# A change to a kernel

A Trainium2 kernel in raw Bass. Each change is traced through the code before it is run; then its result is given, and at the end why.

## The inputs

From the reference program:

~~~python
D_MODEL = 2048
BATCH = 1
SEQ = 256
DEPTH = 1
MIX_WIDTH = D_MODEL
DIFF_WIDTH = MIX_WIDTH // 2
MLA_WIDTH = MIX_WIDTH - DIFF_WIDTH
DH_DIFF = 64
DV_DIFF = 2 * DH_DIFF
H_DIFF = DIFF_WIDTH // DV_DIFF
QK_NOPE = 128
QK_ROPE = 64
QK_HEAD = QK_NOPE + QK_ROPE
V_MLA = 128
H_MLA = MLA_WIDTH // V_MLA
Q_LORA = 512
KV_LORA = 256
ROPE_THETA = 10000.0
D_FF = ((8 * D_MODEL + 3 * 256 - 1) // (3 * 256)) * 256
REL_BUCKETS = 32
REL_MAX_DIST = 128
Q_BLOCK = 128
EPS = 1e-6
Q_DIFF_COLS = H_DIFF * 2 * DH_DIFF
K_DIFF_COLS = H_DIFF * 2 * DH_DIFF
V_DIFF_COLS = H_DIFF * DV_DIFF
IN_COLS = Q_DIFF_COLS + K_DIFF_COLS + V_DIFF_COLS + Q_LORA + KV_LORA + QK_ROPE
MIX_WIDTH_2 = D_MODEL
GROUP_WIDTH = MIX_WIDTH_2 // 4
HEAD_DIM = 128
N_HEADS_PER_MIXER = GROUP_WIDTH // HEAD_DIM
CHUNK = 128
SHORT_CONV = 3
CONFORMER_CONV = 31
POOL_WINDOWS = (2, 4, 8, 16)
POOL_GROUP = GROUP_WIDTH // len(POOL_WINDOWS)
D_FF_2 = ((8 * D_MODEL // 3 + 255) // 256) * 256
PLE_DIM = 256
def setup_inputs(seed=0):
    out = dict(first_inputs(seed))
    for name, value in second_inputs(seed + 1).items():
        if name != "x":
            out[name + "_2"] = value
    return out
def setup_inputs(seed=0):
    import zlib
    import numpy as np
    out = dict(_drawn_inputs(seed))
    spreads = {}
    factors = {'g_norm1': 8.0,
     'g_q_diff': 8.0,
     'g_k_diff': 8.0,
     'lambda_vecs': 8.0,
     'g_subln': 24.021,
     'g_q_a': 8.0,
     'g_kv_a': 8.0,
     'g_q_mla': 8.0,
     'g_k_mla': 8.0,
     'g_norm2': 7.48,
     'sgu_ln_g_2': 49.6,
     'sgu_ln_b_2': 200.0,
     'sgu_b_2': 37.192,
     'cf_conv_b_2': 86.373,
     'cf_ln_g_2': 200.0,
     'cf_ln_b_2': 200.0,
     'norm_ple_g_2': 200.0,
     'norm_mix_g_2': 5.242,
     'pool_w_2': 3.689,
     'pool_scale_2': 8.0,
     'norm_ffn_g_2': 8.0,
     'p_2': 8.0,
     'w_ple_gate_2': 8.0,
     'w_ple_proj_2': 8.0}
    for name, (base, spread) in spreads.items():
        noise = np.random.default_rng([zlib.crc32(name.encode()), seed]).standard_normal(out[name].shape)
        drawn = base * np.exp(spread * noise) if base else spread * noise
        out[name] = __import__('jax').numpy.asarray(drawn.astype(out[name].dtype))
    for name, factor in factors.items():
        out[name] = (out[name] * factor).astype(out[name].dtype)
    return out
~~~

## The kernel

This version passes the check below. Parts that the changes do not touch are left out, as marked.

~~~python
import math
from contextlib import ExitStack
import concourse.bass as bass
import numpy as np
from concourse import mybir
F32 = mybir.dt.float32
F32R = mybir.dt.float32r
I32 = mybir.dt.int32
ALU = mybir.AluOpType
ACT = mybir.ActivationFunctionType
AX = mybir.AxisListType
P = 128
# ... lines 13 to 15 left out
KT = D // P
NW = 512
PK = 2
UP = KT // PK
DFF = 5632
FFN_STEPS = DFF // NW
# ... lines 22 to 43 left out
    return next(g for g in range(len(ADA_GROUPS)) if n < ADA_FIRST[g + 1])
# ... lines 45 to 69 left out
def stages():
# ... lines 71 to 73 left out
    first, n = {}, 0
    for name, size in sizes:
        first[name] = n
        n += size
    return first, n
FIRST, PIECES = stages()
LO_DVE = FIRST["ffn1"] + AHEAD
LO_MIX, LO_POOL, LO_PLE = FIRST["in2"] + 6, FIRST["ffn2"] + UP, FIRST["ple_g"] + 6
LOW_RANGES = ((LO_DVE, True), (LO_MIX, False), (LO_POOL, True), (LO_PLE, False),
# ... lines 83 to 115 stand in the diff
IN1_WOVEN = 3
IN1_BANKS = (0, 2, 4, 2, 0, 2, 0, 2)
# ... lines 118 to 131 left out
LATE, LATE_TILES = 1, 4
# ... lines 133 to 136 left out
LEAD = 4
# ... lines 138 to 144 left out
    return next((k for k in range(b - 1, -1, -1) if aux_bank(k) == aux_bank(b)), None)
def build(nc, io):
    with ExitStack() as ctx:
# ... lines 148 to 150 left out
        def at(name, kb, shape, dt=F32):
            return nc.alloc_sbuf_tensor_at(name, shape, dt, offset=base + int(kb * 1024))
# ... lines 153 to 157 left out
        fm_hi = at("fm_hi", 68, [P, KT, S], F32R)
        fm_lo = at("fm_lo", 84, [P, KT, S], F32R)
# ... lines 160 to 219 left out
        hid_hi = at("hid_hi", 154, [P, 4, S], F32R)
        hid_lo = at("hid_lo", 158, [P, 4, S], F32R)
        last_hi = at("last_hi", 130, [P, 4, S], F32R)
        last_lo = at("last_lo", 134, [P, 4, S], F32R)
# ... lines 224 to 227 left out
        part = at("part", 16, [P, 2, 4, S])
# ... lines 229 to 245 left out
        emb_raw = [at(f"emb_raw{u}", 146 + 4 * u if u < 2 else 122 + 4 * u, [P, PK, NW]) for u in range(4)]
        emb_w_lo = [at(f"emb_w_lo{u}", 146 + 4 * u if u < 2 else 122 + 4 * u, [P, PK, NW], F32R) for u in range(4)]
        emb_w_hi = [at(f"emb_w_hi{u}", 154 + 4 * u if u < 2 else 130 + 4 * u, [P, PK, NW], F32R) for u in range(4)]
        emb_first = at("emb_first", 162, [P, TT, D])
# ... lines 250 to 261 stand in the diff
            if f is None:
                return w_hi[:, p % SPLIT, :, :]
            k = (p - f) % FFN_HI
            return w_hi[:, (f + k) % SPLIT, :, :] if k < SPLIT else w_hi_more[k - SPLIT][:, :, :]
        emb_kept = nc.dram_tensor("emb_kept", (P, TT, D), F32, kind="Internal").ap()
# ... lines 267 to 269 left out
        ps = ctx.enter_context(nc.psum_tensor("ps", [P, 8, NW], F32))
        raw_landed = [sem(f"raw_landed{i}") for i in range(RAW)]
        hi_ready, lo_ready, pieces_used = sem("hi_ready"), sem("lo_ready"), sem("pieces_used")
# ... lines 273 to 275 left out
        unit_read, down_read = sem("unit_read"), sem("down_read")
# ... lines 277 to 294 left out
        tanh_done, hidden_ready, hidden_turned = sem("tanh_done"), sem("hidden_ready"), sem("hidden_turned")
        hid_hi_ready, hid_lo_ready = sem("hid_hi_ready"), sem("hid_lo_ready")
# ... lines 297 to 309 left out
        form_summed, form_hi, form_lo, form_used = sem("form_summed"), sem("form_hi"), sem("form_lo"), sem("form_used")
        sum_copied, drain_step, drained = sem("sum_copied"), sem("drain_step"), sem("drained")
        gate_read, up_read = sem("gate_read"), sem("up_read")
        mixed_raw, mixed_hi_ready, mixed_lo_ready = sem("mixed_raw"), sem("mixed_hi_ready"), sem("mixed_lo_ready")
# ... lines 314 to 349 left out
        def sp_ffn(sp, piece, name, g_view, u_view, d_view, between=None):
# ... lines 351 to 355 left out
            with sp.Fori(0, FFN_STEPS - 1) as i:
                for m in range(24):
                    p = i * 24 + f + 16 + m
                    slot = (f + 16 + m) % RAW
                    if m < 16:
                        part, j = step_source(m)
# ... lines 362 to 450 left out
        def act_block2(env, operand_hi, squares_x, operand_while):
            act, split, splits, split_body = env
# ... lines 453 to 550 left out
            for u in range(4):
# ... lines 552 to 560 left out
                for t in range(TT):
                    if u == 3 and t == 0:
                        act.wait_ge(first_tile, 2)
                    elif u == 3:
                        act.wait_ge(pieces_used, PIECES)
# ... lines 566 to 571 left out
            def scaled(t, first, end):
                act.activation(result[:, t, first:end], result[:, t, first:end], ACT.Copy, scale=x_rstd[:, t:t + 1]).then_inc(last_act, 1)
# ... lines 574 to 581 left out
        def act_ffn(env, name, done, operand_while):
            act, split, splits, split_body = env
            f = FIRST[name]
            a, before = f + 2 * UP, FFN_STEPS - 1 if done else 0
# ... lines 586 to 591 left out
                last.then_inc(tanh_done, 1)
# ... lines 593 to 642 stand in the diff
                operand_while(p, 2, 8, AUX["ple"], col_b[:, 16:32])
# ... lines 644 to 646 left out
        def _(act):
            def split(p, like, rounds, width=NW):
                slot = like % RAW
                act.wait_ge(raw_landed[slot], rounds)
                if like >= SPLIT:
                    act.wait_ge(pieces_used, p + (hi_free(like) - like))
                act.activation(hi_tile(like)[:, :, 0:width], raw[:, slot, :, 0:width], ACT.Copy).then_inc(hi_ready, 1)
# ... lines 654 to 656 left out
            def split_body(i, a, body, which):
                for m in which:
                    p = a + m
                    split(i * body + p, p, i * (16 * (body // RAW)) + 16 * (p // RAW + 1))
# ... lines 661 to 672 left out
            def squares_x(before, u):
                act.wait_ge(x_cols, before + u + 1)
# ... lines 675 to 746 left out
            for u in range(7):
# ... lines 748 to 752 left out
                dst, n = (q_mla, u) if u < 3 else (kv_mla, u - 3)
# ... lines 754 to 874 left out
        def pool_block2(pool, rests, rest_loop):
# ... lines 876 to 881 left out
            pool.tensor_tensor(mix_lo[:, 4:8, :], part[:, 0, :, :], mix_hi[:, 4:8, :], ALU.subtract).then_inc(part_lo, 1)
            pool_ffn(rests, rest_loop, pool, "ffn2", LO_POOL - FIRST["ffn2"], True)
            rests(FIRST["ple_g"] + AHEAD, LO_PLE)
# ... lines 885 to 897 stand in the diff
        def _(pool):
# ... lines 899 to 940 left out
            def rests(a, b, width=NW):
                for p in range(a, min(b, PIECES)):
                    rest(p, p, width)
            def rest_loop(i, a, body, which):
                for m in which:
                    rest(i * body + a + m, a + m)
# ... lines 947 to 965 left out
        def dve_block2(env):
# ... lines 967 to 978 left out
            def drained(banks):
# ... lines 980 to 1147 left out
            def final_tile(t):
# ... lines 1149 to 1154 left out
                dve.sem_inc(rstd_ready, 1)
# ... lines 1156 to 1159 left out
            for u in range(4):
                cols = slice(u * NW, (u + 1) * NW)
                lows(min(FIRST["ple_g"] + UP * (u + 1) + AHEAD, PIECES))
                for t in range(TT):
# ... lines 1164 to 1166 left out
                    if t == TT - 1:
                        dve.sem_inc(unit_read, 1)
# ... lines 1169 to 1176 left out
                    link(last)
        def dve_ffn(env, name, done, next_gain):
# ... lines 1179 to 1196 stand in the diff
                    for t in range(TT):
                        last = dve.scalar_tensor_tensor(hidden[:, t, :], silu_t[:, t, :], x_gate[:, t:t + 1], up[:, t, :], ALU.mult, ALU.mult)
                else:
                    last = dve.scalar_tensor_tensor(hidden[:, :, :], silu_t[:, :, :], 0.5, up, ALU.mult, ALU.mult)
                last.then_inc(hidden_ready, 1)
            def silu_first():
# ... lines 1203 to 1205 left out
                dve.sem_inc(gate_read, 1)
            def hidden_first():
                dve.wait_ge(pieces_used, a)
                if done:
# ... lines 1210 to 1216 stand in the diff
                dve.wait_ge(gate_read, i + done + 2)
            def silu(i):
# ... lines 1219 to 1233 stand in the diff
                dve.tensor_tensor(sums[:, 2, :], ps[:, 5, :], sums[:, 1, :], ALU.subtract).then_inc(drain_step, 1)
                dve.wait_ge(drain_step, i * 2 + 2 * before + 2)
# ... lines 1236 to 1242 stand in the diff
            def landed(i, m):
                p = a + m
                dve.wait_ge(raw_landed[p % RAW], i * (16 * (24 // RAW)) + 16 * (p // RAW + 1))
            def low(i, m):
# ... lines 1247 to 1289 stand in the diff
                dve.wait_ge(down_read, LEAD + m - 3)
                cols, to = slice(d * NW, (d + 1) * NW), x if done else ungated
                for t in range(TT):
                    last = dve.tensor_tensor(to[:, t, cols], ps[:, 4 + 2 * (d % 2) + t, :], to[:, t, cols], ALU.add)
                last.then_inc(down_read, 1)
            def settle(d):
                cols = slice(d * NW, (d + 1) * NW)
                dve.wait_ge(down_read, LEAD + (FFN_STEPS - 3) * 4 + d + 1)
                link(dve.tensor_tensor(ungated[:, :, cols], ungated[:, :, cols], gate2[:, cols].unsqueeze(1).to_broadcast([P, TT, NW]), ALU.mult))
                link(dve.tensor_tensor(x[:, :, cols], x[:, :, cols], ungated[:, :, cols], ALU.add))
            def gated_add(d, b, n, m):
# ... lines 1301 to 1306 left out
                dve.wait_ge(down_read, LEAD + m - 3)
                for t in range(TT):
                    last = dve.tensor_tensor(x[:, t, cols], ps[:, b + t, :], x[:, t, cols], ALU.add)
                last.then_inc(down_read, 1)
            def add_gated(i, d):
                dve.wait_ge(pieces_used, i * 24 + a + 18 + 2 * d)
                gated_add(d, 4 + 2 * (d % 2), d + 1, i * 4 + 4 * done + d)
            def add_last(d, end):
                m = 4 * (done + FFN_STEPS - 1) + d
                dve.wait_ge(pieces_used, end)
# ... lines 1317 to 1351 stand in the diff
                if d:
                    env["operand_lo"](fm_hi, fm_lo, next_gain, 2 * d, 2 * d - 2)
            env["operand_lo"](fm_hi, fm_lo, next_gain, 8, 6)
        @block.vector
        def _(dve):
            counts = {"step": 0, "aux": 0, "stage": OPERANDS["cq"], "low": LO_MIX}
            def link(ins):
                counts["step"] += 1
                ins.then_inc(step, 1)
                dve.wait_ge(step, counts["step"])
# ... lines 1362 to 1438 left out
            def modulation1(e):
# ... lines 1440 to 1442 left out
                dve.sem_inc(aux_drained, 1)
# ... lines 1444 to 1451 left out
            def h1_lo(k):
                dve.wait_ge(stage_hi, k + 1)
                dve.tensor_tensor(fm_lo[:, 2 * k:2 * k + 2, :], fm_t[:, 2 * k:2 * k + 2, :], fm_hi[:, 2 * k:2 * k + 2, :],
                                  ALU.subtract).then_inc(stage_lo, 1)
# ... lines 1456 to 1458 left out
            def copy_unit(r, end, dst, width=NW, scale=None, bank=None):
                dve.wait_ge(pieces_used, end)
                for t in range(TT):
                    src = ps[:, (2 * (r % 2) if bank is None else bank) + t, 0:width]
                    if scale is None:
                        last = dve.tensor_copy(dst(t), src)
                    else:
                        last = dve.tensor_scalar(dst(t), src, scale[:, t:t + 1], None, ALU.mult)
                last.then_inc(unit_read, 1)
# ... lines 1468 to 1474 stand in the diff
            dve.tensor_copy(c_wide[:, :, :], c_act[:, :].unsqueeze(2).to_broadcast([P, KT, 32])).then_inc(c_ready, 1)
            dve.wait_ge(sumsq_act, 1)
            mean_to_rstd(2, D)
            dve.sem_inc(rstd_ready, 1)
# ... lines 1479 to 1500 left out
            for a in range(2):
                link(dve.scalar_tensor_tensor(lam_junk[:, :], lam_rows[:, 2 * a, :], 1.0, lam_rows[:, 2 * a + 1, :],
                                              ALU.mult, ALU.mult, accum_out=lam[:, 2 + a:3 + a]))
                dve.sem_inc(lam_ready, 1)
# ... lines 1505 to 1735 left out
        def pe_block2(env, counts):
# ... lines 1737 to 1827 left out
            pe.wait_ge(down_read, LEAD + 2 * 4 * FFN_STEPS - 1)
# ... lines 1829 to 1834 left out
        def pe_ffn(env, name, done, units, aux_before, operand_after):
            pe, product = env["pe"], env["product"]
            f = FIRST[name]
            a, before = f + 2 * UP, FFN_STEPS - 1 if done else 0
            def gate_first():
                banks, early = (ps[:, 0, :], ps[:, 1, :]), range(LATE_TILES)
                pe.wait_ge(unit_read, units)
                product(fm_hi, fm_lo, KT, f, banks, NW, f, operand_after, part=early)
                if done:
                    env["turn_x"](4, 3)
# ... lines 1845 to 1851 stand in the diff
                        last = pe.transpose(ps[:, bank + k // 2, k % 2 * S + t * P:k % 2 * S + (t + 1) * P],
                                            hidden[:, t, k * P:(k + 1) * P], ident[:, :])
                last.then_inc(hidden_turned, 1)
            def low_wait(i, m):
                by_dve, count = low_count(a + m)
                pe.wait_ge(lo_dve if by_dve else lo_ready, i * LOWS_A_STEP[by_dve] + count)
# ... lines 1858 to 1861 left out
            def piece_tiles(m, kt):
                return hi_tile(a + m)[:, kt, :], w_lo[:, (a + m) % RAW, kt, :]
            def conventional(i, m, k):
                part, j = CONVENTIONAL[k]
                low_wait(i, m)
                for e in range(PK):
# ... lines 1868 to 1875 stand in the diff
            def form(bank, operands, weights, start, stop):
                for e in range(PK):
                    h, l = operands(e)
                    wh, wl = weights(e)
                    last = three_passes(ps[:, bank, :], h, l, wh, wl, start and e == 0, stop and e == PK - 1)
# ... lines 1881 to 1926 stand in the diff
                    b = 4 + 2 * (d % 2)
                    for kt in range(4):
                        m = 16 + 2 * d + kt // PK
                        if kt % PK == 0:
                            low_wait(i, m)
                        wh, wl = piece_tiles(m, kt % PK)
                        for t in range(TT):
                            last = three_passes(ps[:, b + t, :], hid_hi[:, kt, t * P:(t + 1) * P], hid_lo[:, kt, t * P:(t + 1) * P],
                                                wh, wl, kt == 0, kt == 3)
                        if kt % PK == PK - 1:
                            last.then_inc(pieces_used, 1)
# ... lines 1938 to 1951 stand in the diff
            for d in range(4):
                if d >= 2:
                    pe.wait_ge(down_read, LEAD + m + d - 1)
# ... lines 1955 to 1959 left out
        def _(pe):
            counts = {"aux": 0}
            def fill():
                b = counts["aux"]
                counts["aux"] += 1
                before = aux_before(b)
                if before is not None:
                    pe.wait_ge(aux_drained, before + 1)
# ... lines 1968 to 2006 left out
            def unit_by_tiles(r, hi, lo, p, late):
                early = KT - PK * late
# ... lines 2009 to 2059 left out
            def in1(p):
                r, j = in1_piece(p)
                bank, width = IN1_BANKS[r], in1_width(p)
                product(fm_hi, fm_lo, KT, p - j, (ps[:, bank, :], ps[:, bank + 1, :]), width, operand_after=OPERANDS["h1"],
                        part=range(PK * j, PK * j + PK))
# ... lines 2065 to 2248 left out
    for first, end, part in ADA_GROUPS:
# ... lines 2250 to 2303 left out
~~~

## The check

Each version is built for the chip and then run in the instruction-level simulator with its race detector on. The run must end, and the outputs must be finite and agree with the reference within bounds. A version can fail by a data race, a semaphore race, a deadlock, NaN or inf, wrong values, a read of memory that it has not written, or a refusal by the build. The simulator fills memory that was never written with NaN and refuses most reads of bytes that still belong to an earlier tile. The race detector takes semaphore waits and drains, with what follows from them, as order. Queue order serves between TensorE's matmuls and transposes, except in the row-tile case below; on another engine it does not order a compute instruction's write after an earlier compute instruction's read, whatever the distance. It also counts as data races, when nothing orders them, two engines on one PSUM bank and 32-partition quadrant, reads included; two matmuls from different row tiles of one tiling mode into one bank and quadrant; and two Pool instructions in which different Q7 cores both read or both write the same 16 partitions, the cores being counted from each operand's start partition. A wait on an engine's compute instruction covers its earlier compute instructions. Most reads of SBUF or PSUM bytes last written under another tensor's name are refused, padding included.

## Change 1, to the kernel above

~~~diff
--- before.py
+++ after.py
@@ -83,33 +83,46 @@
               (PIECES, True))
 FFN_PIECES = FFN_STEPS * (2 * UP + 4 * 2)
 FFN_HI = 6
-CONVENTIONAL = [(part, j) for part in (0, 1) for j in range(2, UP)]
-STEP_ORDER = [("c", 0), ("b11", 0), ("c", 1), ("sum_u", 0), ("sum_v", 0), ("b22", 0), ("c", 2), ("sum_w", 0), ("b21", 0), ("c", 3),
-              ("sum_z", 0)] + [("c", k) for k in range(4, len(CONVENTIONAL))]
-STEP_PIECES = [item for item in STEP_ORDER if item[0] not in ("sum_u", "sum_w", "sum_z")]
-M_C0, M_B11, M_C1, M_V, M_B22, M_C2, M_B21, M_C3 = range(8)
-LOW_FIRST = M_C3 + 1
-GATE_END = 1 + STEP_PIECES.index(("c", UP - 3))
-TURN_AFTER = ("c", 4)
-SUMS = {"sum_u": 0, "sum_w": 1, "sum_z": 2}
+GROUPS = 2
+CONVENTIONAL = [(part, j) for part in (1, 0) for j in range(2 * GROUPS, UP)]
+STEP_ORDER = (("c", 0), ("b11", 0), ("u", 0), ("v", 0), ("b22", 0), ("c", 1), ("w", 0), ("b21", 0), ("z", 0), ("c", 2),
+              ("b11", 1), ("u", 1), ("v", 1), ("c", 3), ("b22", 1), ("w", 1), ("c", 4), ("b21", 1), ("z", 1), ("c", 5), ("c", 6), ("c", 7))
+STEP_PIECES = [item for item in STEP_ORDER if item[0] not in ("u", "w", "z")]
+STEP_SUMS = [item for item in STEP_ORDER if item[0] in ("u", "v", "w", "z")]
+TURN_AFTER = ("b11", 0)
+def banks_of(kind, k):
+    if kind == "c":
+        return (2 * CONVENTIONAL[k][0], 2 * CONVENTIONAL[k][0] + 1)
+    return {"b11": (4,), "u": (5,), "v": (6,), "b22": (2,), "w": (7,), "b21": (0,), "z": (1,)}[kind]
+def opens_bank(bank, item):
+    return next(other for other in STEP_ORDER if bank in banks_of(*other)) == item
+def closes_bank(bank, item):
+    return next(other for other in STEP_ORDER[::-1] if bank in banks_of(*other)) == item
+def at_piece(kind, k):
+    return STEP_PIECES.index((kind, k))
+def sum_place(kind, k):
+    return {"u": 3 * k, "w": 1, "z": 2}[kind]
 def step_source(m):
     kind, k = STEP_PIECES[m]
-    return {"c": CONVENTIONAL[k], "b11": (0, 2 * k), "sum_v": (1, 2 * k), "b22": (1, 2 * k + 1), "b21": (0, 2 * k + 1)}[kind]
+    return CONVENTIONAL[k] if kind == "c" else {"b11": (0, 2 * k), "v": (1, 2 * k), "b22": (1, 2 * k + 1), "b21": (0, 2 * k + 1)}[kind]
 def ffn_first(p):
     return next((FIRST[name] for name in ("ffn1", "ffn2") if FIRST[name] <= p < FIRST[name] + FFN_PIECES), None)
 def hi_free(p):
     f = ffn_first(p)
     return p + 1 - (FFN_HI if f is not None and p - f >= FFN_HI else SPLIT)
+SUMMED = (("u", 0), ("v", 0), ("w", 0), ("z", 0), ("u", 1), ("v", 1), ("w", 1), ("z", 1))
+USED = [item for item in STEP_ORDER if item[0] in ("u", "w", "z")]
+POOL_LOWS = (11, 13, 14, 15, 16, 17)
 def low_by_dve(p):
     f = ffn_first(p)
     if f is not None and f + 2 * UP <= p < f + FFN_PIECES - UP:
-        return M_B11 <= (p - f - 2 * UP) % 24 <= M_C3
+        return (p - f - 2 * UP) % 24 not in POOL_LOWS
     return next(by_dve for end, by_dve in LOW_RANGES if p < end)
 LOW_COUNTS, low_totals = [], {True: 0, False: 0}
 for low_piece in range(PIECES):
     low_totals[low_by_dve(low_piece)] += 1
     LOW_COUNTS.append((low_by_dve(low_piece), low_totals[low_by_dve(low_piece)]))
-LOWS_A_STEP = {True: M_C3, False: 24 - M_C3}
+LOWS_A_STEP = {True: 24 - len(POOL_LOWS), False: len(POOL_LOWS)}
 def low_count(p):
     return LOW_COUNTS[p]
 IN1_ORDER = (6, 7, 0, 1, 2, 3, 4, 5)
@@ -250,12 +263,13 @@
         emb = at("emb", 162, [P, TT, D])
         ungated = at("ungated", 162, [P, TT, D])
         w_hi_more = [at(f"w_hi_more{k}", kb, [P, PK, NW], F32R) for k, kb in enumerate((178, 182, 100))]
-        sum_raw = [at(f"sum_raw{k}", 16 + 4 * k, [P, PK, NW]) for k in range(3)]
-        sum_w_lo = [at(f"sum_w_lo{k}", 16 + 4 * k, [P, PK, NW], F32R) for k in range(3)]
-        sum_w_hi = [at(f"sum_w_hi{k}", kb, [P, PK, NW], F32R) for k, kb in enumerate((28, 138, 142))]
-        mixed_tiles = at("mixed_tiles", 20, [P, 4, PK, P])
-        mixed_hi = at("mixed_hi", 122, [P, 4, PK, P], F32R)
-        mixed_lo = at("mixed_lo", 126, [P, 4, PK, P], F32R)
+        sum_kb = ((16, 28), (20, 138), (24, 142), (130, 134))
+        sum_raw = [at(f"sum_raw{k}", kb[0], [P, PK, NW]) for k, kb in enumerate(sum_kb)]
+        sum_w_lo = [at(f"sum_w_lo{k}", kb[0], [P, PK, NW], F32R) for k, kb in enumerate(sum_kb)]
+        sum_w_hi = [at(f"sum_w_hi{k}", kb[1], [P, PK, NW], F32R) for k, kb in enumerate(sum_kb)]
+        mixed_tiles = [at(f"mixed_tiles{k}", (20, 24)[k], [P, 4, PK, P]) for k in range(GROUPS)]
+        mixed_hi = [at(f"mixed_hi{k}", (122, 197)[k], [P, 4, PK, P], F32R) for k in range(GROUPS)]
+        mixed_lo = [at(f"mixed_lo{k}", (126, 201)[k], [P, 4, PK, P], F32R) for k in range(GROUPS)]
         sums = at("sums", 189, [P, 4, NW])
         def hi_tile(p):
             f = ffn_first(p)
@@ -593,50 +607,69 @@
             def step_tanh(i):
                 act.wait_ge(gate_read, i + done + 2)
                 gate_tanh(i + 1, sums[:, 0:2, :])
-            def hidden_hi(n, dst=hid_hi, bank=4):
+            def hidden_hi(n, dst=hid_hi, bank=0):
                 act.wait_ge(hidden_turned, n)
                 act.activation(dst[:, :, :].rearrange("p k t -> p (k t)"), ps[:, bank:bank + 2, :].rearrange("p b t -> p (b t)"), ACT.Copy)\
                    .then_inc(hid_hi_ready, 1)
-            def sum_hi(i, k, summed):
-                act.wait_ge(form_summed, i * 4 + 4 * before + summed)
-                act.activation(sum_w_hi[k][:, :, :], sum_raw[k][:, :, :], ACT.Copy).then_inc(form_hi, 1)
-            def forms(i):
-                split_body(i, a, 24, (M_C0, M_B11))
-                sum_hi(i, 0, 1)
-                split_body(i, a, 24, (M_C1,))
-                act.wait_ge(form_summed, i * 4 + 4 * before + 2)
-                split_body(i, a, 24, (M_V, M_B22, M_C2))
-                act.wait_ge(pieces_used, i * 24 + a + M_B11 + 1)
-                act.wait_ge(hidden_ready, i + done + 1)
+            def sum_hi(i, kind, k):
+                act.wait_ge(form_summed, (i + before) * 4 * GROUPS + SUMMED.index((kind, k)) + 1)
+                q = sum_place(kind, k)
+                act.activation(sum_w_hi[q][:, :, :], sum_raw[q][:, :, :], ACT.Copy).then_inc(form_hi, 1)
+            def piece_hi(i, kind, k):
+                if kind == "v":
+                    act.wait_ge(form_summed, (i + before) * 4 * GROUPS + SUMMED.index((kind, k)) + 1)
+                split_body(i, a, 24, (at_piece(kind, k),))
+            def copy_first(i):
+                act.wait_ge(pieces_used, i * 24 + a + at_piece("b11", GROUPS - 1) + 1)
                 act.activation(sums[:, 0, :], ps[:, 4, :], ACT.Copy).then_inc(sum_copied, 1)
-                sum_hi(i, 1, 3)
-                split_body(i, a, 24, (M_B21, M_C3))
-                sum_hi(i, 2, 4)
+            def gate_up_his(i):
+                piece_hi(i, "c", 0)
+                piece_hi(i, "b11", 0)
+                sum_hi(i, "u", 0)
+                piece_hi(i, "v", 0)
+                piece_hi(i, "b22", 0)
+                piece_hi(i, "c", 1)
+                sum_hi(i, "w", 0)
+                hidden_hi(i + done + 1)
+                piece_hi(i, "b21", 0)
+                sum_hi(i, "z", 0)
+                piece_hi(i, "c", 2)
+                piece_hi(i, "b11", 1)
+                sum_hi(i, "u", 1)
+                piece_hi(i, "v", 1)
+                piece_hi(i, "c", 3)
+                piece_hi(i, "b22", 1)
+                copy_first(i)
+                sum_hi(i, "w", 1)
+                piece_hi(i, "c", 4)
+                piece_hi(i, "b21", 1)
+                sum_hi(i, "z", 1)
+                piece_hi(i, "c", 5)
+                piece_hi(i, "c", 6)
+                piece_hi(i, "c", 7)
+            def down_his(i, last=False):
+                split_body(i, a, 24, range(16, 18))
+                step_tanh(i)
+                split_body(i, a, 24, range(18, 22))
+                if last:
+                    hidden_hi(i + done + 2, last_hi)
+                split_body(i, a, 24, range(22, 24))
             splits(f + AHEAD + 2 if done else f + 2 * AHEAD, f + UP + AHEAD + 1)
             if done:
                 act.wait_ge(rstd_ready, 4)
             act.wait_ge(pieces_used, f + 8)
             gate_tanh(0, ps[:, 0:2, :])
             splits(f + UP + AHEAD + 1, f + UP + AHEAD + 3)
-            act.wait_ge(mixed_raw, 2 if done else 1)
-            act.activation(mixed_hi[:, :, :, :], mixed_tiles[:, :, :, :], ACT.Copy).then_inc(mixed_hi_ready, 1)
+            for k in range(GROUPS):
+                act.wait_ge(mixed_raw, GROUPS * (1 if done else 0) + k + 1)
+                act.activation(mixed_hi[k][:, :, :, :], mixed_tiles[k][:, :, :, :], ACT.Copy).then_inc(mixed_hi_ready, 1)
             splits(f + UP + AHEAD + 3, a)
-            forms(0)
             with act.Fori(0, FFN_STEPS - 2) as i:
-                split_body(i, a, 24, range(LOW_FIRST, 14))
-                hidden_hi(i + done + 1)
-                split_body(i, a, 24, range(14, 15))
-                step_tanh(i)
-                split_body(i, a, 24, range(15, 24))
-                forms(i + 1)
+                gate_up_his(i)
+                down_his(i)
             i = FFN_STEPS - 2
-            split_body(i, a, 24, range(LOW_FIRST, 14))
-            hidden_hi(i + done + 1)
-            split_body(i, a, 24, range(14, 15))
-            step_tanh(i)
-            split_body(i, a, 24, range(15, 22))
-            hidden_hi(i + done + 2, last_hi, 0)
-            split_body(i, a, 24, range(22, 24))
+            gate_up_his(i)
+            down_his(i, True)
             p = a + 24 * (FFN_STEPS - 1)
             splits(p, p + AHEAD)
             if done:
@@ -885,13 +918,9 @@
         def pool_ffn(rests, rest_loop, pool, name, first, done):
             f = FIRST[name]
             a, before = f + 2 * UP, FFN_STEPS - 1 if done else 0
-            rests(f + first, a + M_B11)
-            with pool.Fori(0, FFN_STEPS - 2) as i:
-                pool.wait_ge(form_lo, i * 3 + 3 * (before + 1))
-                rest_loop(i, a, 24, range(LOW_FIRST, 24 + M_B11))
-            i = FFN_STEPS - 2
-            pool.wait_ge(form_lo, i * 3 + 3 * (before + 1))
-            rest_loop(i, a, 24, range(LOW_FIRST, 24))
+            rests(f + first, a)
+            with pool.Fori(0, FFN_STEPS - 1) as i:
+                rest_loop(i, a, 24, POOL_LOWS)
             p = a + 24 * (FFN_STEPS - 1)
             rests(p, p + UP + AHEAD)
         @block.gpsimd
@@ -1179,18 +1208,19 @@
             dve, link = env["dve"], env["link"]
             f = FIRST[name]
             a, before = f + 2 * UP, FFN_STEPS - 1 if done else 0
-            def mix_operands():
+            def mix_operands(k):
                 full = sum_raw[0][:, :, :].rearrange("p k n -> p (k n)").rearrange("p (k t) -> p k t", t=S)
                 first, second = slice(0, P), slice(P, S)
-                link(dve.tensor_tensor(full, fm_hi[:, 0:4, :], fm_lo[:, 0:4, :], ALU.add))
-                link(dve.tensor_tensor(mixed_tiles[:, 1, :, :], full[:, 0:2, second], full[:, 2:4, second], ALU.subtract))
-                link(dve.tensor_tensor(mixed_tiles[:, 2, :, :], mixed_tiles[:, 1, :, :], full[:, 0:2, first], ALU.subtract))
-                dve.tensor_tensor(mixed_tiles[:, 3, :, :], full[:, 0:2, first], full[:, 0:2, second], ALU.subtract)
-                link(dve.tensor_tensor(mixed_tiles[:, 0, :, :], mixed_tiles[:, 2, :, :], full[:, 2:4, first], ALU.add))
+                mixed_tile = mixed_tiles[k]
+                link(dve.tensor_tensor(full, fm_hi[:, 4 * k:4 * k + 4, :], fm_lo[:, 4 * k:4 * k + 4, :], ALU.add))
+                link(dve.tensor_tensor(mixed_tile[:, 1, :, :], full[:, 0:2, second], full[:, 2:4, second], ALU.subtract))
+                link(dve.tensor_tensor(mixed_tile[:, 2, :, :], mixed_tile[:, 1, :, :], full[:, 0:2, first], ALU.subtract))
+                dve.tensor_tensor(mixed_tile[:, 3, :, :], full[:, 0:2, first], full[:, 0:2, second], ALU.subtract)
+                link(dve.tensor_tensor(mixed_tile[:, 0, :, :], mixed_tile[:, 2, :, :], full[:, 2:4, first], ALU.add))
                 dve.sem_inc(mixed_raw, 1)
-            def mixed_rest():
-                dve.wait_ge(mixed_hi_ready, 2 if done else 1)
-                dve.tensor_tensor(mixed_lo[:, :, :, :], mixed_tiles[:, :, :, :], mixed_hi[:, :, :, :], ALU.subtract).then_inc(mixed_lo_ready, 1)
+            def mixed_rest(k):
+                dve.wait_ge(mixed_hi_ready, GROUPS * (1 if done else 0) + k + 1)
+                dve.tensor_tensor(mixed_lo[k][:, :, :, :], mixed_tiles[k][:, :, :, :], mixed_hi[k][:, :, :, :], ALU.subtract).then_inc(mixed_lo_ready, 1)
             def hidden_of(j, up):
                 dve.wait_ge(silu_step, j + 1)
                 if done:
@@ -1210,7 +1240,7 @@
                     dve.wait_ge(hidden_turned, done)
                 hidden_of(done, ps[:, 2:4, :])
             def gate_sums(i):
-                dve.wait_ge(pieces_used, i * 24 + a + GATE_END)
+                dve.wait_ge(pieces_used, i * 24 + a + 2 * UP)
                 for t in range(TT):
                     last = dve.tensor_tensor(sums[:, t, :], ps[:, t, :], sums[:, t, :], ALU.add)
                 last.then_inc(gate_read, 1)
@@ -1219,15 +1249,16 @@
                 dve.wait_ge(tanh_done, i + done + 2)
                 dve.scalar_tensor_tensor(silu_t[:, :, :], silu_t[:, :, :], 1.0, sums[:, 0:2, :], ALU.add, ALU.mult).then_inc(silu_step, 1)
             def up_sums(i):
-                dve.wait_ge(pieces_used, i * 24 + a + 2 * UP)
+                dve.wait_ge(pieces_used, i * 24 + a + 1 + max(at_piece("b22", GROUPS - 1), at_piece("c", UP - 2 * GROUPS - 1)))
                 for t in range(TT):
                     last = dve.tensor_tensor(sums[:, 2 + t, :], ps[:, 2 + t, :], sums[:, 2 + t, :], ALU.add)
                 last.then_inc(up_read, 1)
+            def hidden_next(i):
                 dve.wait_ge(up_read, i + before + 1)
                 dve.wait_ge(hidden_turned, i + done + 1)
                 hidden_of(i + done + 1, sums[:, 2:4, :])
             def drain_forms(i):
-                dve.wait_ge(form_used, i * 3 + 3 * before + 3)
+                dve.wait_ge(form_used, (i + before + 1) * 3 * GROUPS + USED.index(("w", GROUPS - 1)) + 1)
                 dve.wait_ge(sum_copied, i + before + 1)
                 dve.tensor_tensor(sums[:, 1, :], ps[:, 7, :], sums[:, 0, :], ALU.add).then_inc(drain_step, 1)
                 dve.wait_ge(drain_step, i * 2 + 2 * before + 1)
@@ -1236,7 +1267,7 @@
                 dve.tensor_tensor(sums[:, 1, :], sums[:, 1, :], ps[:, 6, :], ALU.add)
                 dve.tensor_tensor(sums[:, 3, :], sums[:, 2, :], ps[:, 6, :], ALU.subtract).then_inc(drained, 1)
                 dve.wait_ge(drained, i + before + 1)
-            def hidden_lo(n, hi=hid_hi, lo=hid_lo, bank=4):
+            def hidden_lo(n, hi=hid_hi, lo=hid_lo, bank=0):
                 dve.wait_ge(hid_hi_ready, n)
                 dve.tensor_tensor(lo[:, :, :].rearrange("p k t -> p (k t)"), ps[:, bank:bank + 2, :].rearrange("p b t -> p (b t)"),
                                   hi[:, :, :].rearrange("p k t -> p (k t)"), ALU.subtract).then_inc(hid_lo_ready, 1)
@@ -1247,43 +1278,116 @@
                 p = a + m
                 dve.wait_ge(hi_ready, i * 24 + p + 1)
                 dve.tensor_tensor(w_lo[:, p % RAW, :, :], raw[:, p % RAW, :, :], hi_tile(p), ALU.subtract).then_inc(lo_dve, 1)
-            def sum_low(i, k):
-                dve.wait_ge(form_hi, i * 3 + 3 * before + k + 1)
-                dve.tensor_tensor(sum_w_lo[k][:, :, :], sum_raw[k][:, :, :], sum_w_hi[k][:, :, :], ALU.subtract).then_inc(form_lo, 1)
+            def sum_low(i, kind, k):
+                q = sum_place(kind, k)
+                dve.wait_ge(form_summed, (i + before) * 4 * GROUPS + SUMMED.index(("z" if kind == "w" else "w", k)) + 1)
+                dve.wait_ge(form_hi, (i + before) * 3 * GROUPS + USED.index((kind, k)) + 1)
+                dve.tensor_tensor(sum_w_lo[q][:, :, :], sum_raw[q][:, :, :], sum_w_hi[q][:, :, :], ALU.subtract).then_inc(form_lo, 1)
             def piece_raw(m):
                 return raw[:, (a + m) % RAW, :, :]
-            def summed(i, n):
-                dve.wait_ge(form_summed, i * 4 + 4 * before + n)
-            def forms(i, first=None, adds=None):
-                if adds:
-                    adds(2)
-                dve.wait_ge(form_used, i * 3 + 3 * before + 1)
-                landed(i, M_B11)
-                landed(i, M_V)
-                dve.tensor_tensor(sum_raw[0][:, :, :], piece_raw(M_B11), piece_raw(M_V), ALU.add).then_inc(form_summed, 1)
-                low(i, M_B11)
-                if adds:
-                    adds(3)
-                low(i, M_C1)
-                if first:
-                    first()
-                landed(i, M_B22)
-                dve.tensor_tensor(piece_raw(M_V), piece_raw(M_V), piece_raw(M_B22), ALU.add).then_inc(form_summed, 1)
-                summed(i, 1)
-                dve.tensor_tensor(sum_raw[1][:, :, :], sum_raw[0][:, :, :], piece_raw(M_B22), ALU.add).then_inc(form_summed, 1)
-                sum_low(i, 0)
-                summed(i, 2)
-                low(i, M_V)
-                low(i, M_B22)
-                low(i, M_C2)
-                landed(i, M_B21)
-                summed(i, 3)
-                dve.tensor_tensor(sum_raw[2][:, :, :], sum_raw[1][:, :, :], piece_raw(M_B21), ALU.add).then_inc(form_summed, 1)
-                sum_low(i, 1)
-                low(i, M_B21)
-                low(i, M_C3)
-                summed(i, 4)
-                sum_low(i, 2)
+            def summed(i, kind, k):
+                dve.wait_ge(form_summed, (i + before) * 4 * GROUPS + SUMMED.index((kind, k)) + 1)
+            def place_free(i, kind, k):
+                former = (kind, k - 1) if k and kind != "u" else (kind, k if kind == "u" else GROUPS - 1)
+                step_of = 1 if former[1] < k else 0
+                dve.wait_ge(form_used, (i + before + step_of) * 3 * GROUPS + USED.index(former) + 1)
+            def sum_u(i, k):
+                b11, b12 = at_piece("b11", k), at_piece("v", k)
+                place_free(i, "u", k)
+                landed(i, b11)
+                landed(i, b12)
+                dve.tensor_tensor(sum_raw[sum_place("u", k)][:, :, :], piece_raw(b11), piece_raw(b12), ALU.add).then_inc(form_summed, 1)
+            def sum_v(i, k):
+                b12, b22 = at_piece("v", k), at_piece("b22", k)
+                landed(i, b22)
+                dve.tensor_tensor(piece_raw(b12), piece_raw(b12), piece_raw(b22), ALU.add).then_inc(form_summed, 1)
+            def sum_w(i, k):
+                place_free(i, "w", k)
+                summed(i, "u", k)
+                landed(i, at_piece("b22", k))
+                dve.tensor_tensor(sum_raw[sum_place("w", k)][:, :, :], sum_raw[sum_place("u", k)][:, :, :], piece_raw(at_piece("b22", k)), ALU.add)\
+                   .then_inc(form_summed, 1)
+            def sum_z(i, k):
+                place_free(i, "z", k)
+                landed(i, at_piece("b21", k))
+                summed(i, "w", k)
+                dve.tensor_tensor(sum_raw[sum_place("z", k)][:, :, :], sum_raw[sum_place("w", k)][:, :, :], piece_raw(at_piece("b21", k)), ALU.add)\
+                   .then_inc(form_summed, 1)
+            def piece_low(i, kind, k):
+                needed = {"b11": "u", "v": "v", "b22": "w", "b21": "z"}.get(kind)
+                if needed:
+                    summed(i, needed, k)
+                if kind == "down":
+                    if low_by_dve(a + 16 + k):
+                        low(i, 16 + k)
+                elif low_by_dve(a + at_piece(kind, k)):
+                    low(i, at_piece(kind, k))
+            def down_lows(i, ds):
+                for d in ds:
+                    piece_low(i, "down", d)
+            def early(i, hook=None):
+                piece_low(i, "c", 0)
+                sum_u(i, 0)
+                piece_low(i, "b11", 0)
+                if hook:
+                    hook()
+                sum_v(i, 0)
+                sum_w(i, 0)
+                sum_low(i, "u", 0)
+                piece_low(i, "v", 0)
+                piece_low(i, "b22", 0)
+            def first_lows(i):
+                early(i, hidden_first)
+            def middle(i, last=False):
+                piece_low(i, "c", 1)
+                sum_z(i, 0)
+                hidden_lo(i + done + 1)
+                sum_low(i, "w", 0)
+                piece_low(i, "b21", 0)
+                sum_low(i, "z", 0)
+                piece_low(i, "c", 2)
+                sum_u(i, 1)
+                piece_low(i, "b11", 1)
+                sum_v(i, 1)
+                sum_w(i, 1)
+                sum_low(i, "u", 1)
+                piece_low(i, "v", 1)
+                piece_low(i, "c", 3)
+                piece_low(i, "b22", 1)
+                piece_low(i, "c", 4)
+                sum_z(i, 1)
+                sum_low(i, "w", 1)
+                piece_low(i, "b21", 1)
+                sum_low(i, "z", 1)
+                piece_low(i, "c", 5)
+                drain_forms(i)
+                up_sums(i)
+                piece_low(i, "c", 6)
+                piece_low(i, "c", 7)
+                down_lows(i, (0, 1))
+                gate_sums(i)
+                down_lows(i, (2,))
+                silu(i)
+                down_lows(i, (3,))
+                hidden_next(i)
+            def step_body(i):
+                middle(i)
+                down_lows(i, (4,))
+                add_step(i, 0)
+                down_lows(i, (5, 6))
+                add_step(i, 1)
+                down_lows(i, (7,))
+                add_step(i, 2)
+                early(i + 1, lambda: add_step(i, 3))
+            def last_body(i):
+                middle(i, True)
+                for d in range(4):
+                    down_lows(i, (4 + d,))
+                    (add_step if done else add_gated)(i, d)
+                    if d == 1:
+                        hidden_lo(i + done + 2, last_hi, last_lo)
+                    if not done:
+                        settle(d)
             def add_step(i, d):
                 m = i * 4 + 4 * done + d
                 dve.wait_ge(pieces_used, i * 24 + a + 18 + 2 * d)
@@ -1317,35 +1421,19 @@
                 gated_add(d, 2 * ((d + 1) % 2), 4 + d + 1, m)
                 dve.wait_ge(down_read, LEAD + m + 1)
                 dve.sem_inc(x_cols, 1)
-            def step_body(i, last=False):
-                drain_forms(i)
-                hidden_lo(i + done + 1)
-                if last:
-                    settle(0)
-                    settle(1)
-                gate_sums(i)
-                silu(i)
-                if last:
-                    settle(2)
-                    settle(3)
-                up_sums(i)
-                for d in (0, 1):
-                    (add_gated if last else add_step)(i, d)
-            mix_operands()
+            for k in range(GROUPS):
+                mix_operands(k)
             silu_first()
-            mixed_rest()
-            forms(0, hidden_first)
+            for k in range(GROUPS):
+                mixed_rest(k)
+            first_lows(0)
             if not done:
                 dve.wait_ge(emb_spilled, 16)
                 link(dve.memset(ungated[:, :, :], 0.0))
             with dve.Fori(0, FFN_STEPS - 2) as i:
                 step_body(i)
-                forms(i + 1, adds=lambda d: add_step(i, d))
             i = FFN_STEPS - 2
-            step_body(i, last=not done)
-            hidden_lo(i + done + 2, last_hi, last_lo, 0)
-            for d in (2, 3):
-                (add_step if done else add_gated)(i, d)
+            last_body(i)
             p = a + 24 * (FFN_STEPS - 1)
             for d in range(4):
                 add_last(d, p + 2 * d + 2)
@@ -1468,7 +1556,7 @@
             env = dict(dve=dve, link=link, aux=aux, rsqrt=rsqrt, mean_to_rstd=mean_to_rstd, x_norm=x_norm,
                        operand_lo=operand_lo, lows=lows, copy_unit=copy_unit, counts=counts)
             dve.sem_inc(down_read, LEAD)
-            dve.sem_inc(form_used, 1)
+            dve.sem_inc(form_used, 3 * GROUPS)
             dve.wait_ge(c_tanh_ready, 1)
             link(dve.tensor_scalar(c_tanh[:, :], c_tanh[:, :], 1.0, 0.5, ALU.add, ALU.mult))
             link(dve.tensor_tensor(c_act[:, :], c_tanh[:, :], c_in[:, :], ALU.mult))
@@ -1845,7 +1933,7 @@
                 else:
                     env["turn_y"](2, 4, 8)
                 product(fm_hi, fm_lo, KT, f, banks, NW, f, operand_after, part=range(early.stop, KT))
-            def turn_hidden(n, bank=4):
+            def turn_hidden(n, bank=0):
                 pe.wait_ge(hidden_ready, n)
                 for k in range(4):
                     for t in range(TT):
@@ -1868,8 +1956,8 @@
                     kt = PK * j + e
                     wh, wl = piece_tiles(m, e)
                     for t in range(TT):
-                        first = (k == 0 or part == 1 and t == 1 and CONVENTIONAL[k - 1][0] == 0) and e == 0
-                        final = j == UP - 1 and e == PK - 1
+                        first = opens_bank(2 * part + t, ("c", k)) and e == 0
+                        final = closes_bank(2 * part + t, ("c", k)) and e == PK - 1
                         last = three_passes(ps[:, 2 * part + t, :], fm_hi[:, kt, t * P:(t + 1) * P], fm_lo[:, kt, t * P:(t + 1) * P],
                                             wh, wl, first, final)
                 last.then_inc(pieces_used, 1)
@@ -1881,46 +1969,53 @@
                 return last
             def plain(kt, t):
                 return lambda e: (fm_hi[:, kt + e, t * P:(t + 1) * P], fm_lo[:, kt + e, t * P:(t + 1) * P])
-            def mixture(k):
-                return lambda e: (mixed_hi[:, k, e, :], mixed_lo[:, k, e, :])
-            def sum_tiles(k):
-                return lambda e: (sum_w_hi[k][:, e, :], sum_w_lo[k][:, e, :])
-            def sum_wait(i, k):
-                pe.wait_ge(form_lo, i * 3 + 3 * before + k + 1)
+            def mixture(k, q):
+                return lambda e: (mixed_hi[k][:, q, e, :], mixed_lo[k][:, q, e, :])
+            def sum_tiles(kind, k):
+                q = sum_place(kind, k)
+                return lambda e: (sum_w_hi[q][:, e, :], sum_w_lo[q][:, e, :])
+            def sum_wait(i, kind, k):
+                pe.wait_ge(form_lo, (i + before) * 3 * GROUPS + USED.index((kind, k)) + 1)
             def gate_up(i):
-                pe.wait_ge(gate_read, i + done + 1)
                 for kind, k in STEP_ORDER:
-                    m = STEP_PIECES.index((kind, k)) if (kind, k) in STEP_PIECES else None
+                    m = at_piece(kind, k) if (kind, k) in STEP_PIECES else None
+                    opens = opens_bank(banks_of(kind, k)[0], (kind, k))
+                    closes = closes_bank(banks_of(kind, k)[0], (kind, k))
                     if kind == "c":
+                        if k == 0:
+                            pe.wait_ge(hidden_ready, i + done + 1)
                         conventional(i, m, k)
                     elif kind == "b11":
-                        pe.wait_ge(down_read, LEAD + i * 4 + 4 * done - 1)
+                        if opens:
+                            pe.wait_ge(down_read, LEAD + i * 4 + 4 * done - 1)
                         low_wait(i, m)
-                        form(4, plain(0, 0), lambda e: piece_tiles(m, e), True, True).then_inc(pieces_used, 1)
-                    elif kind == "sum_u":
-                        sum_wait(i, 0)
-                        form(5, mixture(1), sum_tiles(0), True, True).then_inc(form_used, 1)
-                    elif kind == "sum_v":
-                        pe.wait_ge(down_read, LEAD + i * 4 + 4 * done)
+                        form(4, plain(4 * k, 0), lambda e: piece_tiles(m, e), opens, closes).then_inc(pieces_used, 1)
+                    elif kind == "u":
+                        sum_wait(i, kind, k)
+                        form(5, mixture(k, 1), sum_tiles(kind, k), opens, closes).then_inc(form_used, 1)
+                    elif kind == "v":
+                        if opens:
+                            pe.wait_ge(down_read, LEAD + i * 4 + 4 * done)
                         low_wait(i, m)
-                        form(6, mixture(3), lambda e: piece_tiles(m, e), True, True).then_inc(pieces_used, 1)
+                        form(6, mixture(k, 3), lambda e: piece_tiles(m, e), opens, closes).then_inc(pieces_used, 1)
                     elif kind == "b22":
-                        pe.wait_ge(hidden_ready, i + done + 1)
                         low_wait(i, m)
-                        form(2, mixture(0), lambda e: piece_tiles(m, e), True, False).then_inc(pieces_used, 1)
-                    elif kind == "sum_w":
-                        sum_wait(i, 1)
-                        form(7, mixture(2), sum_tiles(1), True, True).then_inc(form_used, 1)
+                        form(2, mixture(k, 0), lambda e: piece_tiles(m, e), opens, closes).then_inc(pieces_used, 1)
+                    elif kind == "w":
+                        sum_wait(i, kind, k)
+                        form(7, mixture(k, 2), sum_tiles(kind, k), opens, closes).then_inc(form_used, 1)
                     elif kind == "b21":
+                        if opens:
+                            pe.wait_ge(hid_lo_ready, i + done + 1)
                         low_wait(i, m)
-                        form(0, plain(2, 0), lambda e: piece_tiles(m, e), False, False).then_inc(pieces_used, 1)
+                        form(0, plain(4 * k + 2, 0), lambda e: piece_tiles(m, e), opens, closes).then_inc(pieces_used, 1)
                     else:
-                        sum_wait(i, 2)
-                        form(1, plain(2, 1), sum_tiles(2), False, False).then_inc(form_used, 1)
+                        sum_wait(i, kind, k)
+                        form(1, plain(4 * k + 2, 1), sum_tiles(kind, k), opens, closes).then_inc(form_used, 1)
                     if (kind, k) == TURN_AFTER:
-                        pe.wait_ge(drained, i + before + 1)
+                        pe.wait_ge(gate_read, i + done + 1)
                         turn_hidden(i + done + 1)
-                pe.wait_ge(hid_lo_ready, i + done + 1)
+                pe.wait_ge(drained, i + before + 1)
             def down(i, ds=range(4)):
                 for d in ds:
                     pe.wait_ge(down_read, LEAD + i * 4 + 4 * done + d - 1)
@@ -1938,14 +2033,15 @@
             gate_first()
             product(fm_hi, fm_lo, KT, f + UP, (ps[:, 2, :], ps[:, 3, :]), NW)
             pe.wait_ge(aux_drained, aux_before)
-            pe.wait_ge(mixed_lo_ready, 2 if done else 1)
+            pe.wait_ge(mixed_lo_ready, GROUPS * (2 if done else 1))
             with pe.Fori(0, FFN_STEPS - 2) as i:
                 gate_up(i)
                 down(i)
             i = FFN_STEPS - 2
             gate_up(i)
             down(i, range(0, 2))
-            turn_hidden(i + done + 2, 0)
+            pe.wait_ge(gate_read, i + done + 2)
+            turn_hidden(i + done + 2)
             down(i, range(2, 4))
             m, p = 4 * (done + FFN_STEPS - 1), a + 24 * (FFN_STEPS - 1)
             pe.wait_ge(hid_lo_ready, done + FFN_STEPS)
~~~

### Trace

1. Hunks in order.
 - Constants: two Winograd groups, new `STEP_ORDER`, `banks_of`/`opens_bank`/`closes_bank`, `POOL_LOWS`, `LOWS_A_STEP`.
 - SBUF: `sum_raw` gains place 3 at 130 with hi at 134; `mixed_*` become two, the second at 24, 197 and 201.
 - ACT: `hidden_hi` reads bank 0; `gate_up_his`, `down_his`; the `hidden_ready` wait before the copy of bank 4 goes.
 - Pool: six lows a step, no `form_lo` wait.
 - DVE: `mix_operands(k)`, `place_free`, `early`, `middle`, `last_body`; `settle(d)` now follows `add_gated`; `form_used` starts at 6.
 - PE: turn into banks 0/1, waits moved in `gate_up`.

2. The piece table. `STEP_PIECES` is c0=0, b11=1, v=2, b22=3, c1=4, b21=5, c2=6, b11'=7, v'=8, c3=9, b22'=10, c4=11, b21'=12, c5..c7=13..15. c0..c3 are part 1, j 4..7; c4..c7 are part 0. With j 0..3 in the forms, all 16 gate/up pieces appear once. Group k uses fm tiles 4k..4k+3, which `plain(4k,0)`, `plain(4k+2,..)` and the mixtures match.

3. Does each PSUM bank get one start per step? Bank 2: c0 opens, b22' closes. Bank 3: c0, c3. Bank 0: b21 opens, c7 closes. Bank 1: z opens, c7 closes. Banks 4 to 7: group 0 opens, group 1 closes. The Trainium skill says a first matmul clears bits over its whole bank, so the transposes into banks 0/1 matter; they come after `("b11", 0)`, before b21 and z open those banks. No open group is lost.

4. Is the turn safe on banks 0/1? `pe.wait_ge(gate_read, i + done + 1)`: at i=0 that is `silu_first`, at i=1 `gate_sums(0)`. ACT reads at `hidden_turned`, DVE after `hid_hi_ready`, and b21 waits `hid_lo_ready, i + done + 1` before writing. z follows in PE's queue. The three engines take turns.

5. Banks 2/3: c0 waits `hidden_ready, i + done + 1`. `hidden_next(i-1)` waits `up_read`, so the read of banks 2/3 is over; at i=0 `hidden_first` reads them itself. Banks 4 to 7: b11 waits `LEAD+4i-1` (add 2 done, freeing 4/5), v waits `LEAD+4i` (add 3, freeing 6/7). `gate_up` ends on `drained`, ahead of `down`. Closed.

6. ACT no longer waits `hidden_ready` before writing `sums[:, 0, :]`. Can it overwrite sums still read by `silu(i-1)`? `hidden_hi(i + done + 1)` sits earlier in `gate_up_his`; it waits `hidden_turned`, which PE raises after `hidden_ready, i + done + 1`, which follows the `silu_step` wait. Ordered by that chain.

7. The counters. `form_used` starts at 6. `place_free(i,"u",k)` wants 6(i+before)+index+1: the previous step's same use. ("w",0) wants index 4, so the previous step's w'. ("w",1) has `step_of` 1: 6(i+1)+2, this step's w. ("z",1): 6(i+1)+3, this step's z. Form order u,w,z,u',w',z' is the same on ACT, DVE and PE. `SUMMED` order u,v,w,z,u',v',w',z' matches DVE.

8. In-place hazards on DVE, where queue order does not cover a write after a read. `sum_v` rewrites b12, which `sum_u` read; `piece_low("b11")` between them waits `summed u`. b22's low waits w, which covers v's read too. `sum_low` of u waits w, that of w waits z. The first `sum_w` writes 20..24 KiB, where `mixed_tiles[0]` was read; the wait on `summed u` covers both earlier `mixed_rest` instructions. `mix_operands(1)` overwrites `full` after the last link of k=0. Its fm_lo[4:8] read comes after the links of k=0, which cover earlier DVE writes.

9. Place 3 shares 130..138 with `last_hi`/`last_lo`. In step 9, PE uses u' before the last turn; ACT writes `last_hi` after `hidden_turned`, DVE `last_lo` after `hid_hi_ready`. `emb_raw2`/`emb_raw3` are also there; the first write of place 3 comes after `hidden_first`'s wait on `pieces_used, a`. Ordered. Whether another tensor lives at 197..205 stands in omitted lines; 205 KiB before the unprinted base is under the usable 208.

10. Low counts. DVE lows run 0..10, 12, 18..23: 18 a step, in rising order, next step's 0..3 after 23. Pool's are 11, 13..17: six. Ranges a..a+239 cover ten steps; Pool's loop has 10 trips and starts after `rests(f + first, a)`. Pool's pieces are no form pieces, so the removed `form_lo` wait protects no summed raw tile visible here. Pool's own waits in `rest` are not printed.

11. Can it deadlock? ACT's split of piece p needs p-6 used. Piece 17 needs c4, which needs w' and Pool's low 11; neither waits on 17. `step_tanh` precedes split 18, and DVE's low 18 follows `gate_sums`, which releases the tanh. `copy_first` needs b11' used, which needs low z, issued earlier on DVE. `early(i+1)` needs piece 19 used for b11's hi; down d=0,1 need no new adds beyond the previous step. `add_step(3)` waits piece 23, whose low is before. Last step: PE turns after piece 19; ACT splits 18..21, then `hidden_hi`, then 22 and 23; DVE does lows 20 and 21, adds 0 and 1, `hidden_lo`, then 22. Consistent.

12. `settle(d)` after `add_gated(i,d)`: the first link of `settle` covers the x write before its read; `down_read` at LEAD+32+d+1 was met by `add_step` of i=8. The sum into x is the same in either order. `drain_forms` waits 6(i+before+1)+5, this step's w', after u' and v' on PE; `up_sums` wants 11 pieces, past c3 and b22'.

13. Weighing: no printed line gives a fault. The riskiest new access is the transpose into banks 0/1, closed by the `gate_read` wait before and the `hid_lo_ready` wait at b21. The remaining risk is an unseen tenant of 197..205 or 130..138, and a small loss of accuracy by the second group. The forecast is a pass.

Verdict before the run: it passes the check (chance of passing: 75 in 100).

### Result

The version passed the check.

## Why change 1 passed

A near version deadlocked:

~~~text
DeadlockException: Deadlock detected!
simulate(): machine quiescent with 31 timeline(s) still parked — deadlock:
  core 0 I-12939: parked on SemWait { wait: SyncWait { sync_type: semaphore, id: 108, ant_name: Some("pieces_used"), wait_mode: sem_ge_reg, wait_value: None, wait_reg: Some("SP_tmp_598") }, receive_overhead_ns: 0 }
  core 0 I-2045: parked on SemWait { wait: SyncWait { sync_type: semaphore, id: 208, ant_name: Some("form_summed"), wait_mode: sem_ge_reg, wait_value: None, wait_reg: Some("Activation_tmp_2042") }, receive_overhead_ns: 8 }
[cut]
~~~

From that version to this one (the hunks that bear on the fault; 5 others are left out):

~~~diff
--- before.py
+++ after.py
@@ -1414,18 +1422,4 @@
                 dve.wait_ge(down_read, LEAD + m + 1)
                 dve.sem_inc(x_cols, 1)
-            def step_body(i, last=False):
-                drain_forms(i)
-                hidden_lo(i + done + 1)
-                if last:
-                    settle(0)
-                    settle(1)
-                gate_sums(i)
-                silu(i)
-                if last:
-                    settle(2)
-                    settle(3)
-                up_sums(i)
-                for d in (0, 1):
-                    (add_gated if last else add_step)(i, d)
             for k in range(GROUPS):
                 mix_operands(k)
~~~

Most easily broken was the order of DVE's sums against ACT and PE. The passing diff deletes the old `def step_body(i, last=False):`, which came after the new one and, by Python's rule that the later definition wins, would replace it.

With the old body, DVE reaches `drain_forms(0)` after `first_lows(0)` and, in the first FFN, the memset of `ungated`, with no further sum or low between. For `before` = 0 it waits `form_used` at 6·1 + 4 + 1 = 11. The semaphore starts at 6, and only the first u use follows: `early` has issued `sum_low` for u alone, and PE then stops at c1, whose low DVE has not made. `early` gives `form_summed` three increments (u, v, w); ACT's `sum_hi(i, "z", 0)` needs 4, which only `middle` supplies by `sum_z(i, 0)`. So DVE never leaves.

The message fits: `I-2045` is parked on `form_summed` with an Activation register, `I-12939` on `pieces_used` with an SP register. It prints no wait value and is cut before any line shown for DVE, so that ACT's wait is the one for z is read from the code: the counts below 4 are all supplied by `early`.

In the passing version `step_body` calls `middle(i)`, which issues the form sums and their lows that `early` left, and DVE's low of c1, before `drain_forms(i)`; of step i's own lows on DVE, only those of the down pieces come after it. The rule comes from Python scoping and the printed waits. The five other hunks are not printed here; the heading of the diff sets them apart from the fault.

The trace in hindsight. The forecast was right. Step 11, with the matched orders of step 7, decided it: every wait has a supplier issued earlier.

Recounted: 18 DVE and 6 Pool lows a step, 240 pieces over ten trips, thresholds 11 for `up_sums` and LEAD+32+d+1 for `settle`.

The trace traced the new `step_body` but did not name the deleted second definition, the line the near run turns on.

Step 10's Pool waits and the tenants of 197..205, and step 8's earlier fm_lo writes, rested on left-out lines; the simulator result settles these for this check, along with step 13's doubt about accuracy. It does not settle the chip.

To carry over. When a change reorders a step by writing a new function of an old name, check that the old definition is gone, since a later one wins and its waits can precede their suppliers.
